# A change to a kernel

A Trainium2 kernel in Tile for eight cores. Each change is traced through the code before it is run; then its result is given, and at the end why.

## The inputs

From the reference program:

~~~python
D_MODEL = 1024
BATCH = 1
SEQ = 1024
DEPTH = 2
D_A = D_MODEL
CONV_W = 3
D_B = D_MODEL
DH_B = 128
G_B = D_B // DH_B
CHUNK = 128
D_C = D_MODEL
DH_C = 64
H_C = D_C // DH_C
QBLK = 128
IN_AB = 4 * D_A + 3 * D_B
IN_C = 4 * D_C
N_EVEN = (DEPTH + 1) // 2
N_ODD = DEPTH // 2
EPS = 1e-6
kernel_name = "hybrid_conv_sgmlp_stickbreak_adaln"
_drawn_inputs = setup_float32
def setup_float32(seed: int = 0) -> dict:
    key = jax.random.key(0)
    ks = jax.random.split(key, 16)
    def nrm(k, shape, scale):
        return jax.random.normal(k, shape, jnp.float32) * scale
    return {
        "x": nrm(ks[0], (BATCH, SEQ, D_MODEL), 1.0),
        "c": nrm(ks[1], (BATCH, D_MODEL), 1.0),
        "ln_g": 1.0 + nrm(ks[2], (DEPTH, D_MODEL), 0.1),
        "ada_w": nrm(ks[3], (DEPTH, D_MODEL, 3 * D_MODEL), D_MODEL ** -0.5),
        "ada_b": nrm(ks[4], (DEPTH, 3 * D_MODEL), 0.1),
        "w_in_ab": nrm(ks[5], (N_EVEN, D_MODEL, IN_AB), D_MODEL ** -0.5),
        "conv_w": nrm(ks[6], (N_EVEN, CONV_W, D_A), CONV_W ** -0.5),
        "sg_norm": 1.0 + nrm(ks[7], (N_EVEN, G_B, DH_B), 0.1),
        "sg_w": nrm(ks[8], (N_EVEN, G_B, CHUNK, CHUNK), CHUNK ** -0.5),
        "sg_b": 1.0 + nrm(ks[9], (N_EVEN, G_B, CHUNK), 0.1),
        "w_out_ab": nrm(ks[10], (N_EVEN, D_A + D_B, D_MODEL), (D_A + D_B) ** -0.5),
        "w_in_c": nrm(ks[11], (N_ODD, D_MODEL, IN_C), D_MODEL ** -0.5),
        "q_norm": 1.0 + nrm(ks[12], (N_ODD, DH_C), 0.1),
        "k_norm": 1.0 + nrm(ks[13], (N_ODD, DH_C), 0.1),
        "w_out_c": nrm(ks[14], (N_ODD, D_C, D_MODEL), D_C ** -0.5),
    }
def setup_float32(seed=0):
    import zlib
    import numpy as np
    out = dict(_drawn_inputs(seed))
    spreads = {}
    factors = {'q_norm': 5.259, 'k_norm': 4.702}
    for name, (base, spread) in spreads.items():
        noise = np.random.default_rng([zlib.crc32(name.encode()), seed]).standard_normal(out[name].shape)
        drawn = base * np.exp(spread * noise) if base else spread * noise
        out[name] = __import__('jax').numpy.asarray(drawn.astype(out[name].dtype))
    for name, factor in factors.items():
        out[name] = (out[name] * factor).astype(out[name].dtype)
    return out
def setup_inputs():
    return {k: jnp.asarray(v).astype(jnp.bfloat16) for k, v in setup_float32(0).items()}
~~~

## The kernel

This version passes the check below.

~~~python
from concourse import bass, mybir
dt = mybir.dt
AF = mybir.ActivationFunctionType
ALU = mybir.AluOpType
ET = mybir.EngineType
BF, FP = dt.bfloat16, dt.float32
S8 = ("core_a", "core_b", "hbm")
GROUPS = [list(range(8))]
EPS = 1e-6
NEG = -60000.0
D = 1024
HT = 512
OT = 64
LNEXP = "natural_log_exp_and_others"
def input_shard_spec():
    return {
        "ada_w": (None, None, S8),
        "ada_b": (None, S8),
        "conv_w": (None, None, S8),
        "sg_norm": (None, S8, None),
        "sg_w": (None, S8, None, None),
        "sg_b": (None, S8, None),
    }
def kernel(tc, ins, outs):
    nc = tc.nc
    out = outs[0]
    pe, act, dve, pool, sp = nc.tensor, nc.scalar, nc.vector, nc.gpsimd, nc.sync
    x = ins["x"][0]
    def after(i, j, sync=True):
        cls = mybir.DependencyClass.Sync if sync else mybir.DependencyClass.NoSync
        tc.add_manual_dep(i.ins, j.ins.name, mybir.DependencyInfo(cls, mybir.DependencyReason.DATA), reason="order")
    with tc.sbuf_pool(name="sb", bufs=1) as sb, tc.sbuf_pool(name="wk", bufs=3) as wk, tc.psum_pool(
        name="ps", bufs=1
    ) as ps, tc.manual_schedule(engines={ET.PE, ET.Activation, ET.DVE}):
        def pair(name, dtype=FP):
            return ps.tile([128, 2, HT], dtype, name=name, tag="pp", bufs=3)
        def obank(name, shape=(128, HT)):
            return ps.tile(list(shape), FP, name=name, tag="o", bufs=1)
        def misc(shape, dtype, name):
            return ps.tile(shape, dtype, name=name, tag="misc", bufs=1)
        def allgather(dst, src, pat, stream, kw="repeat"):
            with tc.collective(replica_groups=GROUPS, shared_outs=[dst], sems=1, stream=stream) as cc:
                (r,) = cc.sems
                inc = cc.remote_dma_broadcast_einops(dst, src, remote_sem=r, **{kw: pat})
                cc.wait_inc(r, inc, acquire=[dst])
        last = [None]
        def load(dst, src, gate=None):
            i = sp.dma_start(out=dst, in_=src)
            if last[0] is not None:
                after(i, last[0], sync=False)
            if gate is not None:
                after(i, gate)
            last[0] = i
            return i
        rows = sb.tile([30, 128], BF, name="rows")
        rows2 = sb.tile([5, 128], BF, name="rows2")
        act.dma_start(out=rows[0:8, :], in_=ins["c"][0].rearrange("(k p) -> k p", p=128))
        act.dma_start(out=rows[8:24, :], in_=ins["ln_g"].rearrange("l (k p) -> (l k) p", p=128))
        act.dma_start(out=rows[24:30, :], in_=ins["ada_b"].rearrange("l (k p) -> (l k) p", p=128))
        ada = [sb.tile([128, 8, 384], BF, name="ada0", tag="ada")]
        adav = ins["ada_w"].rearrange("l (k p) c -> l p k c", p=128)
        pid = sp.partition_id()
        xo = sb.tile([128, D], BF, name="xo")
        xov = x.rearrange("(c r i) d -> r c i d", c=4, r=8)[bass.ds(pid, 1)]
        for c in range(4):
            load(xo[32 * c : 32 * c + 32, :], xov[:, c, :, :].rearrange("o i d -> (o i) d"))
        load(ada[0][:], adav[0])
        w0 = [sb.tile([128, 8, 128], BF, name=f"w0_{j}", tag=f"w0_{j}") for j in range(7)]
        w0v = ins["w_in_ab"][0].rearrange("(k p) (j r c) -> j p k r c", p=128, j=7, r=8)
        w1 = [sb.tile([128, 8, 128], BF, name=f"w1_{j}") for j in range(4)]
        w1v = ins["w_in_c"][0].rearrange("(k p) (j r c) -> j p k r c", p=128, j=4, r=8)
        def load_slice(w, v, j, gate=None):
            return load(w[j][:], v[j][:, :, bass.ds(pid, 1), :].rearrange("p k o c -> p k (o c)"), gate)
        JB, JC, JX, JZ, JU, JV, JG = range(7)
        QJ, KJ, VJ, ZJ = range(4)
        load_slice(w0, w0v, JZ)
        load_slice(w0, w0v, JG)
        load(rows2[0:3, :], ins["conv_w"][0])
        for i, nm in ((3, "q_norm"), (4, "k_norm")):
            for h in range(2):
                load(rows2[i : i + 1, h * 64 : h * 64 + 64], ins[nm][:, :])
        sgw = sb.tile([128, 128], BF, name="sgw")
        load(sgw[:], ins["sg_w"][0, 0])
        sgn = sb.tile([128, 128], BF, name="sgn")
        pool.memset(sgn[:], 0.0)
        load(sgn[0:1, :], ins["sg_norm"][0])
        sgb = sb.tile([128, 128], BF, name="sgb")
        pool.memset(sgb[:], 0.0)
        load(sgb[0:1, :], ins["sg_b"][0])
        def const(name, v):
            t = sb.tile([128, 128], BF, name=name)
            pool.memset(t[:], v)
            return t
        ones = const("ones", 1.0)
        ident = sb.tile([128, 128], BF, name="ident")
        pool.affine_select(ident[:], ones[:], [[-1, 128]], ALU.is_equal, 0.0, base=0, channel_multiplier=1)
        mhalf = sb.tile([128, 4], FP, name="mhalf")
        pool.memset(mhalf[:], -0.5)
        epst = sb.tile([128, 1], FP, name="epst")
        pool.memset(epst[:], EPS)
        ssq = wk.tile([128, 1], FP, name="ssq")
        junk = wk.tile([128, D], BF, name="junk", tag="b1k", bufs=5)
        act.activation(junk[:], xo[:], AF.Square, accum_out=ssq[:])
        pt = misc([128, 30], BF, "pt")
        pe.transpose(pt[:], rows[:], ident[0:30, 0:30])
        wz = sb.tile([128, HT], BF, name="wz")
        dve.memset(wz[:], 0.0)
        warm = pair("warm")
        def warmup(n):
            for i in range(n):
                pe.matmul(warm[:, i % 2, :], ident[:], wz[:], start=True, stop=True)
        warmup(11)
        colv = sb.tile([128, 30], FP, name="colv")
        dve.tensor_copy(colv[:], pt[:])
        cact = sb.tile([128, 8], BF, name="cact")
        act.activation(cact[:], colv[:, 0:8], AF.Silu)
        ms = wk.tile([128, 1], FP, name="ms")
        dve.tensor_scalar(ms[:], ssq[:], 1.0 / D, EPS, ALU.mult, ALU.add)
        rs = wk.tile([128, 1], FP, name="rs")
        pool.tensor_tensor(rs[:], ms[:], mhalf[:, 0:1], ALU.pow)
        xhat = wk.tile([128, D], BF, name="xhat", tag="b1k", bufs=5)
        dve.tensor_scalar(xhat[:], xo[:], rs[:], None, ALU.mult)
        px = pair("px", BF)
        pxv = px[:].rearrange("p a b -> p (a b)").rearrange("p (k t) -> p k t", k=8)
        po = pair("po", BF)
        pov = po[:].rearrange("p a b -> p (a b)").rearrange("p (k t) -> p k t", k=8)
        xhT = [sb.tile([128, 8, n], BF, name=f"xhT{h}") for h, n in enumerate((32, 32, OT))]
        def mod_matvec(l):
            pm = misc([128, 3], FP, f"pm{l}")
            for b in range(3):
                for k in range(8):
                    pe.matmul(pm[:, b : b + 1], ada[l][:, k, b * 128 : b * 128 + 128], cact[:, k : k + 1], start=k == 0, stop=k == 7)
            mm = sb.tile([128, 3], FP, name=f"modm{l}")
            i = dve.tensor_tensor(mm[:], pm[:], colv[:, 24 + 3 * l : 27 + 3 * l], ALU.add)
            ma = sb.tile([128, 8, 3], FP, name=f"moda{l}")
            allgather(ma[:], mm[:], "R p f -> S p R f", f"mod{l}")
            return ma, i
        def mod_finish(l, ma):
            mv = sb.tile([128, 24], FP, name=f"modv{l}")
            i = dve.tensor_copy(mv[:], ma[:].rearrange("p r b -> p (r b)"))
            a = sb.tile([128, 8], FP, name=f"a{l}")
            dve.scalar_tensor_tensor(a[:], mv[:, 8:16], 1.0, colv[:, 8 + 8 * l : 16 + 8 * l], ALU.add, ALU.mult)
            return a, mv[:, 0:8], mv[:, 16:24], i
        ma0, mm0 = mod_matvec(0)
        for k in range(8):
            pe.transpose(pxv[:, k, :], xhat[:, k * 128 : k * 128 + 128], ident[:])
        xq = [sb.tile([128, 8, 8, 32], BF, name=f"xq{c}", tag=("xg0", "xq1")[c]) for c in range(2)]
        xg = {1: sb.tile([128, 8, 8, OT], BF, name="xg1", tag="xg1")}
        for c in range(2):
            dve.tensor_copy(xhT[c][:], pxv[:, :, 32 * c : 32 * c + 32])
            allgather(xq[c][:], xhT[c][:], "R p k f -> S p R k f", f"xa{c}")
        for k in range(8):
            pe.transpose(pov[:, k, :], xo[:, k * 128 : k * 128 + 128], ident[:])
        xoT = sb.tile([128, 8, 128], BF, name="xoT")
        act.copy(xoT[:], pov)
        a0, shift0, gate0, mv0 = mod_finish(0, ma0)
        pt2 = misc([128, 5], BF, "pt2")
        pe.transpose(pt2[:], rows2[:], ident[0:5, 0:5])
        colw = sb.tile([128, 5], FP, name="colw")
        dve.tensor_copy(colw[:], pt2[:])
        gq = sb.tile([128, 1], FP, name="gq")
        dve.tensor_scalar(gq[:], colw[:, 3:4], 0.125, None, ALU.mult)
        gk = colw[:, 4:5]
        warmup(3)
        pw = misc([128, 128], BF, "pw")
        pe.transpose(pw[:], sgw[:], ident[:])
        wT0 = sb.tile([128, 128], BF, name="wT0")
        dve.tensor_copy(wT0[:], pw[:])
        wT = sb.tile([128, 128], BF, name="wT")
        pool.affine_select(wT[:], wT0[:], [[1, 128]], ALU.is_ge, 0.0, base=0, channel_multiplier=-1)
        warmup(3)
        pn = misc([128, 128], FP, "pn")
        pe.matmul(pn[:], ones[:], sgn[:], start=True, stop=True)
        nbc = sb.tile([128, 128], FP, name="nbc")
        dve.tensor_copy(nbc[:], pn[:])
        warmup(4)
        for j in (JC, JX, JV, JB, JU):
            load_slice(w0, w0v, j, mv0)
        hist = [mv0, mv0]
        ada.append(sb.tile([128, 8, 384], BF, name="ada1", tag="ada"))
        def paced(dst, src):
            hist.append(load(dst, src, hist[-2]))
        wo = [sb.tile([128, 8, D], BF, name=f"wo{i}", tag=f"wo{i}") for i in range(2)]
        wov = ins["w_out_ab"][0].rearrange("(b k p) c -> b p k c", p=128, b=2)
        for c in range(2):
            cs = slice(c * HT, c * HT + HT)
            for b in range(2):
                for i in range(2):
                    paced(wo[b][:, 4 * i : 4 * i + 4, cs], wov[b][:, 4 * i : 4 * i + 4, cs])
            if c == 1:
                paced(ada[1][:], adav[1])
        for j in (QJ, KJ):
            hist.append(load_slice(w1, w1v, j, hist[-2]))
        negones = const("negones", -1.0)
        blk = const("blk", 0.0)
        zeros = const("zeros", 0.0)
        big = const("big", 1e38)
        amask = sb.tile([128, 128], BF, name="amask")
        lmask = sb.tile([128, 128], BF, name="lmask")
        negtri = sb.tile([128, 128], BF, name="negtri")
        pool.affine_select(negtri[:], negones[:], [[-1, 128]], ALU.is_ge, 0.0, base=0, channel_multiplier=1)
        pool.affine_select(amask[:], zeros[:], [[1, 128]], ALU.is_gt, NEG, base=0, channel_multiplier=-1)
        pool.affine_select(lmask[:], big[:], [[1, 128]], ALU.is_gt, 0.0, base=0, channel_multiplier=-1)
        pool.memset(blk[0:64, 0:64], 1.0)
        pool.memset(blk[64:128, 64:128], 1.0)
        pc = sb.tile([128, 2 + D], BF, name="pc")
        pool.memset(pc[:, 0:2], 0.0)
        kT = sb.tile([128, D], BF, name="kT")
        vn1 = sb.tile([128, 8, 128], BF, name="vn1")
        vT = sb.tile([128, 1 + D], BF, name="vT")
        pool.memset(vT[:, 0:1], 0.0)
        h0T = [sb.tile([128, 2, 2, HT], BF, name=f"h0T{k}", tag=f"h0T{k}") for k in range(4)]
        def nat(ap):
            return ap.rearrange("p r (c i) -> p c r i", c=2)
        def mod0(dst, src, k, on_act=False):
            if on_act:
                act.activation(dst, src, AF.Identity, bias=shift0[:, k : k + 1], scale=a0[:, k : k + 1])
                return
            dve.tensor_scalar(dst, src, a0[:, k : k + 1], shift0[:, k : k + 1], ALU.mult, ALU.add)
        def modulate_a(c):
            for k in range(8):
                dst = h0T[k // 2][:, k % 2, 0, 256 * c : 256 * c + 256].rearrange("p (r i) -> p r i", r=8)
                mod0(dst, xq[c][:, :, k, :], k, k % 3 == 2)
        def modulate_b():
            for k in range(8):
                dst = h0T[k // 2][:, k % 2, 1, :].rearrange("p (c r i) -> p c r i", c=2, r=8)
                mod0(dst, nat(xg[1][:, :, k, :]), k)
        def proj0(h, j, o):
            for k in range(8):
                pe.matmul(o, w0[j][:, k, :], h0T[k // 2][:, k % 2, h, :], start=k == 0, stop=k == 7)
        ym = [sb.tile([128, 8, 2, 2, 32], BF, name=f"ym{h}") for h in range(2)]
        ya = [sb.tile([128, 8, 2, OT], BF, name=f"ya{h}") for h in range(2)]
        def own(ap):
            return ap.rearrange("p (c r i) -> p c r i", c=2, r=8)
        def yview(h, b):
            return ym[h][:, :, b, :, :].rearrange("p r c i -> p c r i")
        def t512(name):
            return wk.tile([128, HT], BF, name=name, tag="t512", bufs=7)
        def gates(h):
            b = pair("zg")
            n = 2 if h == 0 else 1
            for c in range(n):
                t = slice(c * HT // n, (c + 1) * HT // n)
                for i, j in enumerate((JZ, JG)):
                    for k in range(8):
                        pe.matmul(b[:, i, t], w0[j][:, k, :], h0T[k // 2][:, k % 2, h, t], start=k == 0, stop=k == 7)
            s = wk.tile([128, 2, HT], BF, name="szg", tag="b1k", bufs=5)
            act.activation(s[:], b[:], AF.Silu)
            return s
        def conv(h, s):
            b = pair("cx")
            proj0(h, JC, b[:, 0, :])
            proj0(h, JX, b[:, 1, :])
            acs = t512("acs")
            act.copy(acs[:], b[:, 0, :])
            t0 = 2 + h * HT
            dve.tensor_tensor(pc[:, t0 : t0 + HT], b[:, 1, :], acs[:], ALU.mult)
            c0 = t512("c0")
            dve.tensor_scalar(c0[:], pc[:, t0 : t0 + HT], colw[:, 2:3], None, ALU.mult)
            c1 = t512("c1")
            dve.scalar_tensor_tensor(c1[:], pc[:, t0 - 1 : t0 - 1 + HT], colw[:, 1:2], c0[:], ALU.mult, ALU.add)
            c2 = t512("c2")
            dve.scalar_tensor_tensor(c2[:], pc[:, t0 - 2 : t0 - 2 + HT], colw[:, 0:1], c1[:], ALU.mult, ALU.add)
            c3 = t512("c3")
            dve.tensor_tensor(c3[:], c2[:], s[:, 0, :], ALU.mult)
            return c3
        def vproj(h):
            b = vmm(h)
            return vpost(b)
        def vmm(h, mid=None):
            b = pair("vs")
            for i in range(4):
                if i == 2 and mid:
                    mid()
                for k in range(8):
                    pe.matmul(
                        b[:, 0, i * 128 : i * 128 + 128], h0T[k // 2][:, k % 2, h, i * 128 : i * 128 + 128], w0[JV][:, k, :],
                        start=k == 0, stop=k == 7,
                    )
            return b
        pows = []
        def vpost(b, ln=False):
            vss = wk.tile([128, 4], FP, name="vss")
            for i in range(4):
                vj = wk.tile([128, 128], BF, name="vj")
                act.activation(vj[:], b[:, 0, i * 128 : i * 128 + 128], AF.Square, accum_out=vss[:, i : i + 1])
            if ln:
                vl = wk.tile([128, 4], FP, name="vl")
                act.activation(vl[:], vss[:], AF.Ln, bias=epst[:], scale=1.0 / 128)
                vrs = wk.tile([128, 4], FP, name="vrs")
                act.activation(vrs[:], vl[:], AF.Exp, scale=-0.5)
                return vscale(b, vrs)
            vms = wk.tile([128, 4], FP, name="vms")
            dve.tensor_scalar(vms[:], vss[:], 1.0 / 128, EPS, ALU.mult, ALU.add)
            vrs = wk.tile([128, 4], FP, name="vrs")
            pows.append(pool.tensor_tensor(vrs[:], vms[:], mhalf[:], ALU.pow))
            return vscale(b, vrs)
        def vscale(b, vrs):
            vn = wk.tile([128, HT], BF, name="vn", bufs=2)
            for i in range(4):
                dve.scalar_tensor_tensor(
                    vn[:, i * 128 : i * 128 + 128], b[:, 0, i * 128 : i * 128 + 128], vrs[:, i : i + 1], nbc[:], ALU.mult, ALU.mult
                )
            return b, vn
        def buproj_mm(h):
            b = pair("bu")
            proj0(h, JB, b[:, 0, :])
            proj0(h, JU, b[:, 1, :])
            return b
        def buproj(h, s, c3):
            return bupost(h, buproj_mm(h), s, c3)
        def bupost(h, b, s, c3):
            dve.tensor_tensor(yview(h, 0), own(b[:, 0, :]), own(c3[:]), ALU.mult)
            ub = t512("ub")
            dve.tensor_tensor(ub[:], b[:, 1, :], s[:, 1, :], ALU.mult)
            return ub
        def spatial(h, b, vn, ub):
            for i in range(4):
                o = b[:, 1, i * 128 : i * 128 + 128]
                pe.matmul(o, vn[:, i * 128 : i * 128 + 128], wT[:], start=True, stop=False)
                pe.matmul(o, ones[:], sgb[:], start=False, stop=True)
            dve.tensor_tensor(yview(h, 1), own(b[:, 1, :]), own(ub[:]), ALU.mult)
            allgather(
                ya[h][:].rearrange("p r b i -> p r (b i)"),
                ym[h][:].rearrange("p r b c i -> p r (b c i)"),
                "R p S f -> S p R f",
                f"y{h}",
                kw="rearrange",
            )
        modulate_a(0)
        modulate_a(1)
        sA = gates(0)
        act.copy(xhT[2][:], pxv[:, :, OT:128])
        allgather(xg[1][:], xhT[2][:], "R p k f -> S p R k f", "xa2")
        c3A = conv(0, sA)
        bA, vnA = vproj(0)
        modulate_b()
        ubA = buproj(0, sA, c3A)
        spatial(0, bA, vnA, ubA)
        sB = gates(1)
        c3B = conv(1, sB)
        x1T = [sb.tile([128, 8, OT], FP, name=f"x1T{h}") for h in range(2)]
        xg1 = [sb.tile([128, 8, 8, OT], BF, name=f"xh{h}", tag=f"xg{h}") for h in range(2)]
        def bc(v):
            return v.unsqueeze(2).broadcast_to([128, 8, OT])
        evac = {}
        def out0(h, between=None):
            sq = wk.tile([128, 8, OT], BF, name="sq", tag="o64", bufs=4)
            for half in range(2):
                if half == 1 and between:
                    between()
                b = obank("o0", (128, 4, OT)) if half == 0 else misc([128, 4, OT], FP, "o0b")
                for ct in range(4):
                    for k in range(16):
                        c = (4 * half + ct) * 128
                        pe.matmul(b[:, ct, :], wo[k // 8][:, k % 8, c : c + 128], ya[h][:, k % 8, k // 8, :], start=k == 0, stop=k == 15)
                hs = slice(4 * half, 4 * half + 4)
                for ct in range(4):
                    c = 4 * half + ct
                    evac[half] = dve.scalar_tensor_tensor(
                        x1T[h][:, c, :], b[:, ct, :], gate0[:, c : c + 1], xoT[:, c, h * OT : h * OT + OT], ALU.mult, ALU.add
                    )
                act.activation(sq[:, hs, :], x1T[h][:, hs, :], AF.Square)
            return sq
        def rstd1(sq):
            pss = misc([128, OT], FP, "pss")
            for ct in range(8):
                pe.matmul(pss[:], ones[:], sq[:, ct, :], start=ct == 0, stop=ct == 7)
            lnm = wk.tile([128, OT], FP, name="lnm", bufs=2)
            act.activation(lnm[:], pss[:], AF.Ln, bias=epst[:], scale=1.0 / D)
            rstd = wk.tile([128, OT], FP, name="rstd", bufs=2)
            act.activation(rstd[:], lnm[:], AF.Exp, scale=-0.5)
            return rstd[:].unsqueeze(1).broadcast_to([128, 8, OT])
        def f64(name):
            return wk.tile([128, 8, OT], FP, name=name, tag="f1k", bufs=4)
        def share1(h, h1):
            allgather(xg1[h][:], h1[:], "R p k f -> S p R k f", f"xb{h}")
        def split1(h, gate):
            hi = wk.tile([128, 8, OT], BF, name="hi", tag="o64", bufs=4)
            after(pool.tensor_copy(hi[:], x1T[h][:]), gate)
            lo = wk.tile([128, 8, OT], BF, name="lo", tag="o64", bufs=4)
            pool.tensor_tensor(lo[:], x1T[h][:], hi[:], ALU.subtract)
            return hi, lo
        def natural1(h, hl, b, eng):
            for cc in range(2):
                for s2 in range(2):
                    for n, v in enumerate(hl):
                        for q in range(4):
                            pe.matmul(
                                b[32 * q : 32 * q + 32, cc, s2 * 128 : s2 * 128 + 128], v[:, 2 * q + s2, 32 * cc : 32 * cc + 32], ident[:],
                                start=n == 0, stop=n == 1,
                            )
            eng(x1n[h][:], b)
        def gate_natural(gate):
            gd = wk.tile([128, 8, 128], BF, name="gd", tag="b1k", bufs=5)
            i = pool.tensor_tensor(
                gd[:], ident[:].unsqueeze(1).broadcast_to([128, 8, 128]), gate1.unsqueeze(2).broadcast_to([128, 8, 128]), ALU.mult
            )
            after(i, gate)
            return gd
        def gate_natural_mm(gd):
            b = misc([128, 256], FP, "gnp")
            for s2 in range(2):
                for q in range(4):
                    pe.matmul(
                        b[32 * q : 32 * q + 32, s2 * 128 : s2 * 128 + 128], ones[:, 0:32], gd[:, 2 * q + s2, :], start=True, stop=True
                    )
            act.copy(gnat[:], b[:])
        gnat = sb.tile([128, 256], FP, name="gnat")
        x1n = [sb.tile([128, 2, 256], FP, name=f"x1n{h}") for h in range(2)]
        qT = [sb.tile([128, HT], BF, name=f"qT{h}") for h in range(2)]
        zT = [None, None]
        zsp = [sb.tile([128, HT], FP, name=f"zsp{h}") for h in range(2)]
        def proj1(h, j, o, ks=range(8)):
            for k in ks:
                pe.matmul(own(o), w1[j][:, k, :], nat(xg1[h][:, :, k, :]), start=k == 0, stop=k == 7)
        def qksquare(b):
            s = wk.tile([128, 2, HT], BF, name="qsq", tag="b1k", bufs=5)
            act.activation(s[:], b[:], AF.Square)
            return s
        def qkstat1(s, r, t, m=None):
            m = misc([128, HT], FP, "qss1")[:] if m is None else m
            pe.matmul(m, blk[:], s[:, t, :], start=True, stop=True)
            act.activation(r[:, t, :], m, AF.Ln, bias=epst[:], scale=1.0 / 64)
            act.activation(r[:, t, :], r[:, t, :], AF.Exp, scale=-0.5)
        def qapply(h, b, r):
            return dve.scalar_tensor_tensor(qT[h][:], b[:, 0, :], gq[:], r[:, 0, :], ALU.mult, ALU.mult)
        def kapply(h, b, r):
            return dve.scalar_tensor_tensor(kT[:, h * HT : h * HT + HT], b[:, 1, :], gk, r[:, 1, :], ALU.mult, ALU.mult)
        def vcopy(h, b, on_act=False):
            t = 1 + h * HT
            (act.copy if on_act else dve.tensor_copy)(vT[:, t : t + HT], b)
            dv = t512("dv")
            dve.tensor_tensor(dv[:], vT[:, t - 1 : t - 1 + HT], vT[:, t : t + HT], ALU.subtract)
            return dv
        def vtrans(h, dv, t=None):
            t = misc([128, HT], BF, "vtp") if t is None else t
            for i in range(4):
                pe.transpose(t[:, i * 128 : i * 128 + 128], dv[:, i * 128 : i * 128 + 128], ident[:])
            dve.tensor_copy(vn1[:, 4 * h : 4 * h + 4, :], t[:].rearrange("p (i c) -> p i c", c=128))
        Lb, St = {}, {}
        lpair = {}
        def c0f(h, j):
            return max(0, 128 * j - HT * h)
        def score(h, j):
            nb = 4 * (h + 1)
            a = c0f(h, j)
            z = pair("z")
            for hd in range(2):
                p = slice(64 * hd, 64 * hd + 64)
                pe.matmul(z[:, hd, a:], kT[p, j * 128 : j * 128 + 128], qT[h][p, a:], start=True, stop=True)
            if j % 2:
                lpair[j // 2] = (
                    sb.tile([128, 2, 2, HT], BF, name=f"la{j}") if h == 0 else sb.tile([128, 2, 2, HT], BF, name=f"lb{j}", tag=f"h0T{j // 2}")
                )
            lb = lpair[j // 2][:, j % 2]
            act.activation(lb[:, :, a:], z[:, :, a:], AF.Softplus)
            if j >= 4 * h:
                d = lb[:, :, a : a + 128]
                dve.tensor_tensor(d, d, lmask[:].unsqueeze(1).broadcast_to([128, 2, 128]), ALU.min)
            Lb[h, j] = lb
            if j < nb - 1:
                b1, b2 = c0f(h, j + 1), min(HT, c0f(h, j + 2))
                up = Lb[h, j + 1]
                if j + 1 == nb - 1:
                    St[h, j] = up
                else:
                    s = sb.tile([128, 2, HT], BF, name=f"s{h}{j}", **(dict(tag=f"w0_{j}") if h else {}))
                    if b2 > b1:
                        dve.tensor_copy(s[:, :, b1:b2], up[:, :, b1:b2])
                    dve.tensor_tensor(s[:, :, b2:], up[:, :, b2:], St[h, j + 1][:, :, b2:], ALU.add)
                    St[h, j] = s
        def zsoft(h, b, on_act=False):
            zT[h] = sb.tile([128, HT], BF, name=f"zT{h}", tag="zT")
            act.activation(zsp[h][:], b, AF.Softplus, scale=-1.0)
            (act.copy if on_act else dve.tensor_copy)(zT[h][:], b)
        zs = {}
        def zgate(h):
            sig = t512("sig")
            act.activation(sig[:], zsp[h][:], AF.Exp, scale=-1.0)
            t = wk.tile([128, HT], BF, name="zs", bufs=2)
            dve.tensor_tensor(t[:], zT[h][:], sig[:], ALU.mult)
            zs[h] = t
        def weights(h, i, hds):
            I = 4 * h + i
            nj = I + 1
            q = slice(i * 128, i * 128 + 128)
            g = pair("arg")
            gf = g[:].rearrange("p a b -> p (a b)")
            w = wk.tile([128, 2, HT], BF, name="w", tag="b1k", bufs=5)
            wf = w[:].rearrange("p a b -> p (a b)")
            res = []
            for n, hd in enumerate(hds):
                base = n * HT
                for j in range(nj):
                    o = gf[:, base + j * 128 : base + j * 128 + 128]
                    pe.matmul(o, negtri[:], Lb[h, j][:, hd, q], start=True, stop=False)
                    if j < I:
                        pe.matmul(o, negones[:], St[h, j][:, hd, q], start=False, stop=True)
                    else:
                        pe.matmul(o, ident[:], amask[:], start=False, stop=True)
                    res.append((hd, j, wf[:, base + j * 128 : base + j * 128 + 128]))
            if len(hds) == 2:
                act.activation(w[:, :, 0 : nj * 128], g[:, :, 0 : nj * 128], AF.Exp)
            else:
                act.activation(wf[:, 0 : nj * 128], gf[:, 0 : nj * 128], AF.Exp)
            return h, i, nj, res
        def boundary(h):
            o = obank(f"o{h}")
            pe.matmul(o[:], ident[:], vT[:, h * HT : h * HT + HT], start=True, stop=False, skip_group_check=True)
            return o
        def values(o, *sts):
            todo = sorted(((j, hd, w, st[1], st[2]) for st in sts for hd, j, w in st[3]), key=lambda t: t[:2])
            for j, hd, w, i, nj in todo:
                p = slice(64 * hd, 64 * hd + 64)
                pe.matmul(o[p, i * 128 : i * 128 + 128], vn1[:, j, p], w, start=False, stop=j == nj - 1, skip_group_check=True)
        late = {}
        def load_late(gate):
            late["woc"] = woc = sb.tile([128, 8, D], BF, name="woc", tag="wo0")
            late["fa"] = sb.tile([128, 8 * D], BF, name="fa", tag="wo1")
            v = ins["w_out_c"][0].rearrange("(k p) c -> p k c", p=128)
            for i in range(4):
                hist.append(load(woc[:, 2 * i : 2 * i + 2, :], v[:, 2 * i : 2 * i + 2, :], gate if i < 2 else hist[-2]))
        def exchange(o, h, cs):
            n = 32 * len(cs)
            m = sb.tile([128, 8, n], BF, name=f"ozm{cs[0]}")
            g = sb.tile([128, 8, n], BF, name=f"oza{cs[0]}")
            q = slice((cs[0] - 2 * h) * 256, (cs[-1] + 1 - 2 * h) * 256)
            sh = dict(c=len(cs), r=8)
            dve.tensor_tensor(
                m[:].rearrange("p r (c i) -> p c r i", c=len(cs)),
                o[:, q].rearrange("p (c r i) -> p c r i", **sh),
                zs[h][:, q].rearrange("p (c r i) -> p c r i", **sh),
                ALU.mult,
            )
            allgather(g[:], m[:], "R p S f -> S p R f", f"o{cs[0]}", kw="rearrange")
            return g
        def out1(cs, g, b=None):
            n = len(cs)
            b = misc([128, n, 256], FP, "o1") if b is None else b
            for cc in range(n):
                for k in range(8):
                    for q in range(4):
                        pe.matmul(
                            b[32 * q : 32 * q + 32, cc, :], g[:, k, 32 * cc : 32 * cc + 32], late["woc"][:, k, 256 * q : 256 * q + 256],
                            start=k == 0, stop=k == 7,
                        )
            return b
        def emit(cs, b):
            n, h = len(cs), cs[0] // 2
            t = wk.tile([128, n, 256], FP, name="x2t", tag="x2t", bufs=2)
            dve.tensor_tensor(t[:], b[:], gnat[:].unsqueeze(1).broadcast_to([128, n, 256]), ALU.mult)
            f = wk.tile([128, n, 256], BF, name="fin", tag="fin", bufs=2)
            eng = pool if h == 0 else dve
            c0 = cs[0] - 2 * h
            eng.tensor_tensor(f[:], t[:], x1n[h][:, c0 : c0 + n, :], ALU.add)
            o0 = cs[0] * 2048
            fa = late["fa"][:, o0 : o0 + n * 2048].rearrange("p (r f) -> p r f", r=8)
            allgather(fa, f[:].rearrange("p c d -> p (c d)"), "R p f -> S p R f", f"f{cs[0]}")
            for i, c in enumerate(cs):
                for q in range(4):
                    (act if q % 2 and c == 3 else sp).dma_start(
                        out=out[0, c * 256 : c * 256 + 256, 256 * q : 256 * q + 256].rearrange("(r i) d -> i r d", i=32),
                        in_=fa[32 * q : 32 * q + 32, :, 256 * i : 256 * i + 256],
                    )
        ma1 = []
        act.preload_act_table_set(LNEXP)
        sq0 = out0(0)
        rbs = []
        def late_mod():
            ma1.append(mod_matvec(1)[0])
            rbs.append(rstd1(sq0))
        vB = vmm(1, late_mod)
        pb = pair("bu")
        xr = f64("xr")
        dve.tensor_tensor(xr[:], x1T[0][:], rbs[0], ALU.mult)
        m1 = mod_finish(1, ma1[0])
        a1, shift1, gate1 = m1[:3]
        h1 = wk.tile([128, 8, OT], BF, name="h1", tag="o64", bufs=4)
        dve.tensor_tensor(xr[:], xr[:], bc(a1[:]), ALU.mult)
        g1 = dve.tensor_tensor(h1[:], xr[:], bc(shift1), ALU.add)
        share1(0, h1)
        proj0(1, JB, pb[:, 0, :])
        proj0(1, JU, pb[:, 1, :])
        bB, vnB = vpost(vB, True)
        ubB = bupost(1, pb, sB, c3B)
        spatial(1, bB, vnB, ubB)
        bA = pair("qk")
        proj1(0, QJ, bA[:, 0, :])
        sqA = wk.tile([128, 2, HT], BF, name="qsqA", tag="b1k", bufs=5)
        rA = wk.tile([128, 2, HT], FP, name="qrsA", tag="f1k", bufs=4)
        act.activation(sqA[:, 0, :], bA[:, 0, :], AF.Square)
        mA = pair("qss")
        def qfirst():
            qkstat1(sqA, rA, 0, mA[:, 0, :])
        sq1 = out0(1, qfirst)
        for j in (VJ, ZJ):
            hist.append(load_slice(w1, w1v, j, evac[0]))
        xa = f64("xa")
        gx = dve.tensor_tensor(xa[:], x1T[1][:], bc(a1[:]), ALU.mult)
        hl0 = split1(0, evac[0])
        gd = gate_natural(evac[0])
        proj1(0, KJ, bA[:, 1, :])
        rb = rstd1(sq1)
        xr = f64("xr")
        dve.tensor_tensor(xr[:], xa[:], rb, ALU.mult)
        h1 = wk.tile([128, 8, OT], BF, name="h1", tag="o64", bufs=4)
        dve.tensor_tensor(h1[:], xr[:], bc(shift1), ALU.add)
        share1(1, h1)
        hl = split1(1, gx)
        act.activation(sqA[:, 1, :], bA[:, 1, :], AF.Square)
        vz = pair("vz")[:, 0, :]
        proj1(0, VJ, vz, range(4))
        qkstat1(sqA, rA, 1, mA[:, 1, :])
        proj1(0, VJ, vz, range(4, 8))
        qapply(0, bA, rA)
        load_late(kapply(0, bA, rA))
        gate_natural_mm(gd)
        natural1(0, hl0, ps.tile([128, 2, 256], FP, name="xnp", tag="o", bufs=1)[:], act.copy)
        bz = misc([128, HT], FP, "bz")[:]
        proj1(0, ZJ, bz)
        vt = vcopy(0, vz)
        score(0, 3)
        vtrans(0, vt, ps.tile([128, HT], BF, name="vtp", tag="o", bufs=1))
        zsoft(0, bz, True)
        score(0, 2)
        natural1(1, hl, ps.tile([128, 2, 256], FP, name="xnp1", tag="o", bufs=1)[:], act.copy)
        score(0, 1)
        bB = pair("qk")
        proj1(1, QJ, bB[:, 0, :])
        score(0, 0)
        proj1(1, KJ, bB[:, 1, :])
        act.preload_act_table_set(LNEXP)
        zgate(0)
        sqB = qksquare(bB)
        rB = wk.tile([128, 2, HT], FP, name="qrsB", tag="f1k", bufs=4)
        oA = boundary(0)
        w0_ = weights(0, 0, (0, 1))
        qkstat1(sqB, rB, 0)
        w1_ = weights(0, 1, (0, 1))
        qapply(1, bB, rB)
        qkstat1(sqB, rB, 1)
        values(oA, w0_)
        kapply(1, bB, rB)
        w2_ = weights(0, 2, (0, 1))
        values(oA, w1_)
        w3_ = weights(0, 3, (0, 1))
        values(oA, w2_)
        bv = misc([128, HT], FP, "bv")
        score(1, 7)
        score(1, 6)
        proj1(1, VJ, bv[:])
        values(oA, w3_)
        gA = exchange(oA, 0, (0, 1))
        score(1, 5)
        vt = vcopy(1, bv[:], True)
        score(1, 4)
        bz = obank("bz")
        proj1(1, ZJ, bz[:], range(4))
        score(1, 3)
        proj1(1, ZJ, bz[:], range(4, 8))
        zsoft(1, bz[:])
        vtrans(1, vt)
        score(1, 2)
        score(1, 1)
        score(1, 0)
        b1 = out1((0, 1), gA)
        act.preload_act_table_set(LNEXP)
        st = {}
        for i in range(4):
            for hd in range(2):
                st[i, hd] = weights(1, i, (hd,))
                if (i, hd) == (0, 0):
                    emit((0, 1), b1)
                if (i, hd) == (2, 0):
                    zgate(1)
                if (i, hd) == (0, 1):
                    oB = boundary(1)
            if i:
                values(oB, st[i - 1, 0], st[i - 1, 1])
            if i == 2:
                gB = exchange(oB, 1, (2,))
        b2 = out1((2,), gB)
        values(oB, st[3, 0], st[3, 1])
        gC = exchange(oB, 1, (3,))
        emit((2,), b2)
        b3 = out1((3,), gC)
        emit((3,), b3)
~~~

## The check

Each version is built for the chip and then run in the instruction-level simulator with its race detector on. The run must end, and the outputs must be finite and agree with the reference within bounds. A version can fail by a data race, a semaphore race, a deadlock, NaN or inf, wrong values, a read of memory that it has not written, or a refusal by the build. The simulator fills memory that was never written with NaN and refuses most reads of bytes that still belong to an earlier tile. Tile gives a tile its slot at its first write; tiles of one tag take their slots in the order in which the code first writes them, while other ready work may be reordered; a deadlock over slots is found when the kernel is built.

## Change 1, to the kernel above

~~~diff
--- before.py
+++ after.py
@@ -32,8 +32,12 @@
     with tc.sbuf_pool(name="sb", bufs=1) as sb, tc.sbuf_pool(name="wk", bufs=3) as wk, tc.psum_pool(
         name="ps", bufs=1
     ) as ps, tc.manual_schedule(engines={ET.PE, ET.Activation, ET.DVE}):
-        def pair(name, dtype=FP):
-            return ps.tile([128, 2, HT], dtype, name=name, tag="pp", bufs=3)
+        turn = [0]
+        def pair(name, dtype=FP, slot=None):
+            if slot is None:
+                slot = turn[0] % 3
+            turn[0] = slot + 1
+            return ps.tile([128, 2, HT], dtype, name=name, tag=f"pp{slot}", bufs=1)
         def obank(name, shape=(128, HT)):
             return ps.tile(list(shape), FP, name=name, tag="o", bufs=1)
         def misc(shape, dtype, name):
@@ -340,7 +344,8 @@
         sB = gates(1)
         c3B = conv(1, sB)
         x1T = [sb.tile([128, 8, OT], FP, name=f"x1T{h}") for h in range(2)]
-        xg1 = [sb.tile([128, 8, 8, OT], BF, name=f"xh{h}", tag=f"xg{h}") for h in range(2)]
+        xg1 = sb.tile([128, 8, 8, OT], BF, name="xh0", tag="xg0")
+        xg2 = sb.tile([128, 2, 8, 8, 32], BF, name="xh1", tag="xg1")
         def bc(v):
             return v.unsqueeze(2).broadcast_to([128, 8, OT])
         evac = {}
@@ -373,8 +378,6 @@
             return rstd[:].unsqueeze(1).broadcast_to([128, 8, OT])
         def f64(name):
             return wk.tile([128, 8, OT], FP, name=name, tag="f1k", bufs=4)
-        def share1(h, h1):
-            allgather(xg1[h][:], h1[:], "R p k f -> S p R k f", f"xb{h}")
         def split1(h, gate):
             hi = wk.tile([128, 8, OT], BF, name="hi", tag="o64", bufs=4)
             after(pool.tensor_copy(hi[:], x1T[h][:]), gate)
@@ -405,7 +408,7 @@
                     pe.matmul(
                         b[32 * q : 32 * q + 32, s2 * 128 : s2 * 128 + 128], ones[:, 0:32], gd[:, 2 * q + s2, :], start=True, stop=True
                     )
-            act.copy(gnat[:], b[:])
+            dve.tensor_copy(gnat[:], b[:])
         gnat = sb.tile([128, 256], FP, name="gnat")
         x1n = [sb.tile([128, 2, 256], FP, name=f"x1n{h}") for h in range(2)]
         qT = [sb.tile([128, HT], BF, name=f"qT{h}") for h in range(2)]
@@ -413,7 +416,11 @@
         zsp = [sb.tile([128, HT], FP, name=f"zsp{h}") for h in range(2)]
         def proj1(h, j, o, ks=range(8)):
             for k in ks:
-                pe.matmul(own(o), w1[j][:, k, :], nat(xg1[h][:, :, k, :]), start=k == 0, stop=k == 7)
+                t = nat(xg1[:, :, k, :]) if h == 0 else xg2[:, :, :, k, :]
+                pe.matmul(own(o), w1[j][:, k, :], t, start=k == 0, stop=k == 7)
+        def proj1c(c, j, o):
+            for k in range(8):
+                pe.matmul(o[:, 256 * c : 256 * c + 256], w1[j][:, k, :], xg2[:, c, :, k, :], start=k == 0, stop=k == 7)
         def qksquare(b):
             s = wk.tile([128, 2, HT], BF, name="qsq", tag="b1k", bufs=5)
             act.activation(s[:], b[:], AF.Square)
@@ -442,10 +449,10 @@
         lpair = {}
         def c0f(h, j):
             return max(0, 128 * j - HT * h)
-        def score(h, j):
+        def score(h, j, slot=None):
             nb = 4 * (h + 1)
             a = c0f(h, j)
-            z = pair("z")
+            z = pair("z", slot=slot)
             for hd in range(2):
                 p = slice(64 * hd, 64 * hd + 64)
                 pe.matmul(z[:, hd, a:], kT[p, j * 128 : j * 128 + 128], qT[h][p, a:], start=True, stop=True)
@@ -470,10 +477,10 @@
                         dve.tensor_copy(s[:, :, b1:b2], up[:, :, b1:b2])
                     dve.tensor_tensor(s[:, :, b2:], up[:, :, b2:], St[h, j + 1][:, :, b2:], ALU.add)
                     St[h, j] = s
-        def zsoft(h, b, on_act=False):
+        def zsoft(h, b):
             zT[h] = sb.tile([128, HT], BF, name=f"zT{h}", tag="zT")
             act.activation(zsp[h][:], b, AF.Softplus, scale=-1.0)
-            (act.copy if on_act else dve.tensor_copy)(zT[h][:], b)
+            dve.tensor_copy(zT[h][:], b)
         zs = {}
         def zgate(h):
             sig = t512("sig")
@@ -481,11 +488,11 @@
             t = wk.tile([128, HT], BF, name="zs", bufs=2)
             dve.tensor_tensor(t[:], zT[h][:], sig[:], ALU.mult)
             zs[h] = t
-        def weights(h, i, hds):
+        def weights(h, i, hds, slot=None):
             I = 4 * h + i
             nj = I + 1
             q = slice(i * 128, i * 128 + 128)
-            g = pair("arg")
+            g = pair("arg", slot=slot)
             gf = g[:].rearrange("p a b -> p (a b)")
             w = wk.tile([128, 2, HT], BF, name="w", tag="b1k", bufs=5)
             wf = w[:].rearrange("p a b -> p (a b)")
@@ -579,12 +586,14 @@
         h1 = wk.tile([128, 8, OT], BF, name="h1", tag="o64", bufs=4)
         dve.tensor_tensor(xr[:], xr[:], bc(a1[:]), ALU.mult)
         g1 = dve.tensor_tensor(h1[:], xr[:], bc(shift1), ALU.add)
-        share1(0, h1)
+        allgather(xg1[:], h1[:], "R p k f -> S p R k f", "xb0")
         proj0(1, JB, pb[:, 0, :])
         proj0(1, JU, pb[:, 1, :])
         bB, vnB = vpost(vB, True)
         ubB = bupost(1, pb, sB, c3B)
         spatial(1, bB, vnB, ubB)
+        s0 = turn[0] % 3
+        s1, s2 = (s0 + 1) % 3, (s0 + 2) % 3
         bA = pair("qk")
         proj1(0, QJ, bA[:, 0, :])
         sqA = wk.tile([128, 2, HT], BF, name="qsqA", tag="b1k", bufs=5)
@@ -597,85 +606,94 @@
         for j in (VJ, ZJ):
             hist.append(load_slice(w1, w1v, j, evac[0]))
         xa = f64("xa")
-        gx = dve.tensor_tensor(xa[:], x1T[1][:], bc(a1[:]), ALU.mult)
+        dve.tensor_tensor(xa[:], x1T[1][:], bc(a1[:]), ALU.mult)
         hl0 = split1(0, evac[0])
         gd = gate_natural(evac[0])
-        proj1(0, KJ, bA[:, 1, :])
+        proj1(0, KJ, bA[:, 1, :], range(5))
         rb = rstd1(sq1)
+        proj1(0, KJ, bA[:, 1, :], range(5, 8))
         xr = f64("xr")
-        dve.tensor_tensor(xr[:], xa[:], rb, ALU.mult)
-        h1 = wk.tile([128, 8, OT], BF, name="h1", tag="o64", bufs=4)
-        dve.tensor_tensor(h1[:], xr[:], bc(shift1), ALU.add)
-        share1(1, h1)
+        for c in range(2):
+            t = slice(32 * c, 32 * c + 32)
+            dve.tensor_tensor(xr[:, :, t], xa[:, :, t], rb[:, :, t], ALU.mult)
+            h1c = wk.tile([128, 8, 32], BF, name="h1c", bufs=2)
+            gx = dve.tensor_tensor(h1c[:], xr[:, :, t], bc(shift1)[:, :, t], ALU.add)
+            allgather(xg2[:, c], h1c[:], "R p k f -> S p R k f", f"xb1{c}")
         hl = split1(1, gx)
         act.activation(sqA[:, 1, :], bA[:, 1, :], AF.Square)
-        vz = pair("vz")[:, 0, :]
+        vz = pair("vz", slot=s2)[:, 0, :]
         proj1(0, VJ, vz, range(4))
         qkstat1(sqA, rA, 1, mA[:, 1, :])
+        act.preload_act_table_set("softplus")
         proj1(0, VJ, vz, range(4, 8))
         qapply(0, bA, rA)
         load_late(kapply(0, bA, rA))
+        bz = misc([128, HT], FP, "bz")[:]
+        proj1(0, ZJ, bz, range(2))
+        score(0, 3, s1)
+        score(0, 2, s0)
+        vt = vcopy(0, vz)
+        proj1(0, ZJ, bz, range(2, 5))
+        score(0, 1, s2)
+        proj1(0, ZJ, bz, range(5, 8))
+        score(0, 0, s1)
+        zsoft(0, bz)
+        act.preload_act_table_set(LNEXP)
+        vtrans(0, vt, ps.tile([128, HT], BF, name="vtp", tag="o", bufs=1))
+        natural1(0, hl0, ps.tile([128, 2, 256], FP, name="xnp", tag="o", bufs=1)[:], dve.tensor_copy)
         gate_natural_mm(gd)
-        natural1(0, hl0, ps.tile([128, 2, 256], FP, name="xnp", tag="o", bufs=1)[:], act.copy)
-        bz = misc([128, HT], FP, "bz")[:]
-        proj1(0, ZJ, bz)
-        vt = vcopy(0, vz)
-        score(0, 3)
-        vtrans(0, vt, ps.tile([128, HT], BF, name="vtp", tag="o", bufs=1))
-        zsoft(0, bz, True)
-        score(0, 2)
-        natural1(1, hl, ps.tile([128, 2, 256], FP, name="xnp1", tag="o", bufs=1)[:], act.copy)
-        score(0, 1)
-        bB = pair("qk")
-        proj1(1, QJ, bB[:, 0, :])
-        score(0, 0)
-        proj1(1, KJ, bB[:, 1, :])
-        act.preload_act_table_set(LNEXP)
+        bB = pair("qk", slot=s0)
+        proj1c(0, QJ, bB[:, 0, :])
+        proj1c(1, QJ, bB[:, 0, :])
+        natural1(1, hl, ps.tile([128, 2, 256], FP, name="xnp1", tag="o", bufs=1)[:], dve.tensor_copy)
+        sqB = wk.tile([128, 2, HT], BF, name="qsq", tag="b1k", bufs=5)
+        rB = wk.tile([128, 2, HT], FP, name="qrsB", tag="f1k", bufs=4)
+        act.activation(sqB[:, 0, :], bB[:, 0, :], AF.Square)
+        proj1(1, KJ, bB[:, 1, :], range(4))
+        qkstat1(sqB, rB, 0)
+        proj1(1, KJ, bB[:, 1, :], range(4, 8))
+        w0_ = weights(0, 0, (0, 1), s1)
+        act.activation(sqB[:, 1, :], bB[:, 1, :], AF.Square)
+        oA = boundary(0)
+        w1_ = weights(0, 1, (0, 1), s2)
+        qkstat1(sqB, rB, 1)
+        qapply(1, bB, rB)
+        kapply(1, bB, rB)
         zgate(0)
-        sqB = qksquare(bB)
-        rB = wk.tile([128, 2, HT], FP, name="qrsB", tag="f1k", bufs=4)
-        oA = boundary(0)
-        w0_ = weights(0, 0, (0, 1))
-        qkstat1(sqB, rB, 0)
-        w1_ = weights(0, 1, (0, 1))
-        qapply(1, bB, rB)
-        qkstat1(sqB, rB, 1)
-        values(oA, w0_)
-        kapply(1, bB, rB)
-        w2_ = weights(0, 2, (0, 1))
-        values(oA, w1_)
-        w3_ = weights(0, 3, (0, 1))
+        w2_ = weights(0, 2, (0, 1), s1)
+        values(oA, w0_, w1_)
+        w3_ = weights(0, 3, (0, 1), s2)
+        act.preload_act_table_set("softplus")
+        bv = misc([128, HT], FP, "bv")
+        proj1(1, VJ, bv[:])
+        score(1, 7, s0)
         values(oA, w2_)
-        bv = misc([128, HT], FP, "bv")
-        score(1, 7)
-        score(1, 6)
-        proj1(1, VJ, bv[:])
+        score(1, 6, s1)
         values(oA, w3_)
         gA = exchange(oA, 0, (0, 1))
-        score(1, 5)
-        vt = vcopy(1, bv[:], True)
-        score(1, 4)
+        score(1, 5, s2)
+        vt = vcopy(1, bv[:])
         bz = obank("bz")
         proj1(1, ZJ, bz[:], range(4))
+        score(1, 4)
+        proj1(1, ZJ, bz[:], range(4, 8))
         score(1, 3)
-        proj1(1, ZJ, bz[:], range(4, 8))
-        zsoft(1, bz[:])
         vtrans(1, vt)
         score(1, 2)
+        zsoft(1, bz[:])
         score(1, 1)
         score(1, 0)
+        act.preload_act_table_set(LNEXP)
         b1 = out1((0, 1), gA)
-        act.preload_act_table_set(LNEXP)
+        oB = boundary(1)
         st = {}
         for i in range(4):
             for hd in range(2):
                 st[i, hd] = weights(1, i, (hd,))
                 if (i, hd) == (0, 0):
                     emit((0, 1), b1)
-                if (i, hd) == (2, 0):
+                if (i, hd) == (1, 0):
                     zgate(1)
-                if (i, hd) == (0, 1):
-                    oB = boundary(1)
             if i:
                 values(oB, st[i - 1, 0], st[i - 1, 1])
             if i == 2:
~~~

### Trace

1. The diff in order:
 - `pair` goes from one tag `pp` with three buffers to tags `pp0`, `pp1`, `pp2` with one buffer each, chosen by `turn` or `slot`.
 - `xg1` becomes one tile (tag `xg0`). A new `xg2` `[128,2,8,8,32]` takes tag `xg1`.
 - `share1` is removed. `gnat` is copied by DVE.
 - `proj1` reads `xg2` for h=1, and `proj1c` is new.
 - `score` and `weights` take a slot. `zsoft` loses its ACT copy.
 - The second half's `h1` becomes two `h1c` pieces, each with its own gather (`xb10`, `xb11`).
 - Two `"softplus"` table preloads appear, and the score, value, natural and boundary phases are reordered.

2. Slots before the qk phase. `turn` runs: warm 0, px 1, po 2, zg(0) 0, cx(0) 1, vs(0) 2, bu(0) 0, zg(1) 1, cx(1) 2, vs(1) 0, pb 1.
 - cx(0) follows px, whose last reader `act.copy(xhT[2][:], pxv[:, :, OT:128])` stands before `conv(0, sA)`.
 - cx(1) follows vs(0), last read in `spatial(0, ...)`, which is earlier.
 - vs(1) follows bu(0), read in `bupost(0)`. pb follows zg(1), read by its Silu.
 - After pb `turn` is 2, so s0=2, s1=0, s2=1.

3. Does an explicit slot ever name a tile whose reader comes later?
 - qk bA takes 2 (cx(1) is done). qss mA takes 0 (vs(1) is done in `spatial(1)`).
 - vz takes 1 (pb was read in `bupost`).
 - score(0,3) takes 0: both `qkstat1(sqA, ...)` reads of mA precede it.
 - score(0,2) takes 2: `qapply` and `kapply` of bA precede it.
 - score(0,1) takes 1: `vt = vcopy(0, vz)` is coded just before it.
 - score(0,0) takes 0 after score(0,3)'s Softplus. bB takes 2 after score(0,2).
 - The weights of half 0 take 0, 1, 0, 1, each freed by its Exp.
 - score(1,7) takes 2 after `kapply(1, bB, rB)`. The scores 6 and 5 take 0 and 1.
 - Then `turn`=2, so scores 4, 3, 2, 1, 0 take 2, 0, 1, 2, 0, and the last weights continue from 1. Each predecessor is one Softplus or Exp, already issued.
 No cycle arises here.

4. Tag `misc`, one bank. `bz` is held from `proj1(0, ZJ, bz, range(2))` to `zsoft(0, bz)`. Between them come only scores, `vcopy` and the rest of `proj1(0, ZJ, ...)`, with no `misc` request. `gate_natural_mm(gd)` follows, then the two `qss1`, then `bv`, which is held until `vcopy(1, bv[:])`. Then come vtp and b1, with b1 read by `emit((0, 1), b1)`. The order closes.

5. Tag `o`: vtp, xnp, xnp1, oA until `exchange(oA, ...)`, then bz until `zsoft(1, bz[:])`, then oB. `boundary(1)` now precedes the weights loop. It reads `vT` columns 512 to 1023. Column 512 came from `vcopy(0)`, and the rest from `vcopy(1)`. PSUM is 3×2+1+1 = 8 banks.

6. SBUF rings.
 - `b1k` (5): junk 0, xhat 1, sA 2, sB 3, sqA 4, gd 0, sqB 1, w0 2, w1 3, w2 4, w3 0. gd is read by `gate_natural_mm` before w3, and sqA is finished before w2. Half 1 starts at 1. The write of st(2,1) reuses slot 1 after `values(oB, st[0,0], st[0,1])`, and (3,1) reuses 3 after i=2's values.
 - `o64` (4): sq0, h1, sq1, hi0, lo0 on sq0's slot, hi1 on h1's, lo1 on sq1's. All three predecessors have been read.
 - `f1k` (4): xr, rA, xa, xr, then rB on the first xr. Clean.

7. Is the space still enough? `h1c` adds 2×512 = 1024 bytes per partition. The printed sb tiles sum to about 159890 bytes, and the wk rings with `h1c` to 51172. The total is 211062 against about 208 KiB, the usable figure the Trainium skill gives on its SBUF page. Rounding small tiles up to 32 bytes adds roughly 650. It fits with over 1 KiB left.

8. The split gather. `xg2[:, c]` is `[128,8,8,32]` = p R k f, matching `"R p k f -> S p R k f"` with source `h1c` `[128,8,32]`. It is the same form as `xq[c]`. The two halves are disjoint, and the `h1c` ring of two is never reused. The tag `xg1` predecessor, `xg[1]`, was read by `modulate_b`, long before. Slot size is 8192 bytes both ways. Several gathers into one tile already occur with `fa`. `gx` is now the last piece's add, and it serves as the gate in `split1(1, gx)`.

9. Indices. For h=1 `xg2[:, :, :, k, :]` is p c r i = 2×8×32, the layout of `own(o)`. In `proj1c` the output `o[:, 256*c : 256*c+256]` is 256 columns in order (r i), and the moving operand `xg2[:, c, :, k, :]` is 8×32 in the same order. The count and the order agree. The ranks differ, though: `[128,256]` against `[128,8,32]`, where the other projection wraps its output with `own`. Whether the builder demands equal ranks is not printed, so this remains a risk rather than a fault.

10. Accumulation flags. `proj1c(0, QJ, ...)` finishes with stop at k=7 before `proj1c(1, ...)` starts on other columns of the same bank. The Trainium skill's PSUM page says `first_mm` clears bits over the bank, not data, so columns 0 to 255 survive. The split groups (`KJ` range(5) then 5 to 8, `ZJ` in three parts) are interrupted only by matmuls into other banks. `values(oA, w0_, w1_)` adds onto bits set by `boundary(0)`.

11. Table sets. Between the first `"softplus"` preload and `LNEXP`, ACT runs only the score Softplus and `zsoft`'s. The copies moved to DVE. The second span holds the same kinds. The Exp of w3 precedes it, and the Exps of half 1 follow `LNEXP`. Whether a set of exactly the name `"softplus"` exists is not visible.

12. In-order cross-engine check around the moved natural sums. PE waits for `hl` from Pool, which waits for `gx` on DVE, issued much earlier. DVE's copies wait for PE work that stands earlier in PE order. `zgate(0)` precedes `exchange(oA, ...)`, and `zgate(1)` at (1,0) precedes gB. `zT` has one slot, and its first tile is read in `zgate(0)` before `zsoft(1)`. DVE reads of PSUM take one PSUM input each (`gnat`, `x1n`). No deadlock emerges.

13. Weighing. No race, cycle, stale read or index fault was found. The riskiest new access is PE's write of score(0,1) into vz's slot 1, closed by `vt = vcopy(0, vz)` coded ahead of it. What remains is build legality: the rank difference in `proj1c` and the table-set name. The forecast is a pass.

Verdict before the run: it passes the check (chance of passing: 77 in 100).

### Result

The version passed the check.

## Why change 1 passed

A near version deadlocked:

~~~text
concourse.bass_interp.DeadlockException: Deadlock detected!
Tile vz_1067 (needed by I-1068, InstMatmult from kernel.py::420) is waiting for a slot of tag 'pp2' of pool 'ps' (bufs=1); all of that tag's slots are held by qk_857.
If the tiles on a line above must be live at the same time, raise bufs= for their tag or give some of them another tag.
Core 0, ins I-1069, InstMatmult from kernel.py::420 deadlocked waiting for instruction I-1068, InstMatmult from kernel.py::420 to start in instruction I-1069
Core 0, ins I-1070, InstMatmult from kernel.py::420 deadlocked waiting for instruction I-1069, InstMatmult from kernel.py::420 to start in instruction I-1070
[cut]
~~~

From that version to this one (the hunks that bear on the fault; 3 others are left out):

~~~diff
--- before.py
+++ after.py
@@ -593,4 +593,6 @@
         ubB = bupost(1, pb, sB, c3B)
         spatial(1, bB, vnB, ubB)
+        s0 = turn[0] % 3
+        s1, s2 = (s0 + 1) % 3, (s0 + 2) % 3
         bA = pair("qk")
         proj1(0, QJ, bA[:, 0, :])
@@ -620,5 +622,5 @@
         hl = split1(1, gx)
         act.activation(sqA[:, 1, :], bA[:, 1, :], AF.Square)
-        vz = pair("vz", slot=2)[:, 0, :]
+        vz = pair("vz", slot=s2)[:, 0, :]
         proj1(0, VJ, vz, range(4))
         qkstat1(sqA, rA, 1, mA[:, 1, :])
~~~

The tightest place is the first explicit slot, `vz = pair("vz", slot=s2)[:, 0, :]`. The `turn` count gives pb slot 1, so `bA = pair("qk")` takes 2 and `mA` takes 0. With `s0 = turn[0] % 3` read just before qk, s0, s1, s2 are 2, 0, 1, and vz lands on pb's slot, last read in `bupost(1, pb, sB, c3B)`, earlier in the code.

The near version wrote `slot=2`, the slot of the qk tile. Its message says so: vz_1067 waits for tag `pp2`, held by qk_857, and I-1069 and I-1070 queue behind I-1068.

The way back is likely this; the message does not print it. qk is last read by `kapply(0, bA, rA)`, which needs `rA[:, 1, :]` from `qkstat1(sqA, rA, 1, mA[:, 1, :])`. That matmul stands after vz's first matmuls on PE, whose order `tc.manual_schedule` fixes. So vz would wait for a release that needs work queued behind vz.

The rule is from the code and message: with `bufs=1` and an engine's order fixed by `tc.manual_schedule`, a tile needs its predecessor's last reader not to depend on work issued after it on that engine.

Tile finds such a deadlock while building, so nothing reaches a chip.

The trace in hindsight. The forecast was right. Steps 2 and 3 decided it: the `turn` count, and "vz takes 1 (pb was read in `bupost`)", which is the line the near version broke. Step 13 named `score(0, 1)` on vz's slot as riskiest; that access is sound, but the near version failed earlier, at vz's own first write.

Step 7 recounts to 159890 + 51172 = 211062 bytes, with 650 of padding leaving about 1,100.

The pass settles two open doubts: the builder takes the `[128, 256]` output against the `[128, 8, 32]` operand in `proj1c` (step 9), and it accepts the set name `"softplus"` (step 11). Both had rested on unseen builder behaviour.

To carry over. When a rotating PSUM tag is split into single-buffer tags picked by slot number, count the rotation up to the first explicit slot. Check that the predecessor's last reader needs nothing issued later on the waiting engine.
